# A change to a kernel

A Trainium2 kernel in raw Bass. Each change is traced through the code before it is run; then its result is given, and at the end why.

## The inputs

From the reference program:

~~~python
D_MODEL = 1024
BATCH = 1
SEQ = 256
DEPTH = 2
EPS = 1e-6
HG_HEADS = 4
HG_HEAD_DIM = 128
HG_DIM = HG_HEADS * HG_HEAD_DIM
GLA_HEADS = 4
GLA_DK = 64
GLA_DV = 128
GLA_KDIM = GLA_HEADS * GLA_DK
GLA_VDIM = GLA_HEADS * GLA_DV
GLA_RANK = 16
GLA_TAU = 16.0
LA_CHUNK = 64
NSA_HEADS = 8
NSA_KV_GROUPS = 2
NSA_REP = NSA_HEADS // NSA_KV_GROUPS
NSA_DH = 64
NSA_DIM = NSA_HEADS * NSA_DH
NSA_KV_DIM = NSA_KV_GROUPS * NSA_DH
CMP_STRIDE = 16
CMP_BLK = 2 * CMP_STRIDE
CMP_HID = 128
SLC_BLK = 64
N_SEL = 16
WIN = 512
Q_BLOCK = 128
ROPE_THETA = 500000.0
ROT_DIM = NSA_DH // 4
N_BRANCH = 3
FF_DIM = ((8 * D_MODEL // 3 + 255) // 256) * 256
IN_SPLITS = (HG_DIM, HG_DIM, HG_DIM, HG_DIM,
             GLA_KDIM, GLA_KDIM, GLA_VDIM, GLA_RANK, GLA_VDIM,
             NSA_DIM, NSA_KV_DIM, NSA_KV_DIM, NSA_KV_DIM, NSA_KV_DIM, NSA_KV_DIM, NSA_KV_DIM,
             3 * NSA_HEADS,
             N_BRANCH * D_MODEL)
IN_COLS = sum(IN_SPLITS)
CHUNK = 64
N_ODD = DEPTH // 2
def setup_inputs(seed=0):
    out = dict(first_inputs(seed))
    for name, value in second_inputs(seed + 1).items():
        if name != "x":
            out[name + "_2"] = value
    return out
def setup_inputs(seed=0):
    import zlib
    import numpy as np
    out = dict(_drawn_inputs(seed))
    spreads = {}
    factors = {'hg_lb': 2.908,
     'hg_norm_g': 4.204,
     'gla_norm_g': 3.474,
     'cmp_pos_k': 22.271,
     'pool_scale_2': 3.583,
     'rel_bias_2': 4.864,
     'ssm_conv_b_2': 5.849,
     'ssm_D_2': 3.702,
     'ssm_norm_w_2': 3.419,
     'moe_b_group_2': 17.644,
     'moe_b_expert_2': 22.626,
     'cmp_pos_v': 2.886,
     'norm2_g': 3.132}
    for name, (base, spread) in spreads.items():
        noise = np.random.default_rng([zlib.crc32(name.encode()), seed]).standard_normal(out[name].shape)
        drawn = base * np.exp(spread * noise) if base else spread * noise
        out[name] = __import__('jax').numpy.asarray(drawn.astype(out[name].dtype))
    for name, factor in factors.items():
        out[name] = (out[name] * factor).astype(out[name].dtype)
    return out
~~~

## The kernel

This version passes the check below. Parts that the changes do not touch are left out, as marked.

~~~python
from contextlib import ExitStack
import numpy as np
import concourse.bass as bass
from concourse import mybir
ALU = mybir.AluOpType
ACT = mybir.ActivationFunctionType
F32 = mybir.dt.float32
U32 = mybir.dt.uint32
AX_X = mybir.AxisListType.X
P = 128
T = 256
TT = T // P
D = 1024
KD = D // P
# ... lines 15 to 18 left out
BLOCKS = 8
UNIT = BLOCKS * P
RING = 4
BANK = 512
HG_H, HG_D = 4, 128
GLA_H, GLA_DK, GLA_DV, GLA_RANK = 4, 64, 128, 16
GLA_TAU = 16.0
NSA_H, NSA_G, NSA_DH = 8, 2, 64
CMP_STRIDE, CMP_BLK, CMP_HID = 16, 32, 128
NCMP = T // CMP_STRIDE - 1
ROT = NSA_DH // 4
# ... lines 30 to 32 left out
KF = FF // P
LEVELS = 7
CHUNK = 64
POOL_WINDOWS = (2, 4, 8, 16)
ATT_H, ATT_DH = 8, 64
# ... lines 38 to 40 left out
SSM_H, SSM_P, SSM_G, SSM_N, SSM_CONV = 32, 64, 8, 128, 4
# ... lines 42 to 46 left out
    at, out = 0, {}
# ... lines 48 to 51 left out
CONST, N_CONST = columns([
    ("ident", P), ("ones", P), ("upper", P + P), ("chunk_neg", P), ("count", 4 * 16), ("iota4", 4), ("iota8", 8),
    ("rot", P), ("cos", T), ("sin", T), ("causal_neg", 3 * P), ("cmp_neg", TT * 32), ("cmp_keep", TT * 32),
# ... lines 55 to 57 left out
PAR1, N_PAR1 = columns([
    ("norm1", KD), ("norm2", KD), ("hg_norm", HG_H), ("gla_norm", GLA_H), ("gla_b", 2), ("gla_w2", 2 * P),
    ("pos_k", 16), ("pos_v", 16), ("w2_k", P), ("w2_v", NSA_DH),
# ... lines 61 to 69 left out
_at = 0
for _n, _w in (("hq", 512), ("hf", 512), ("hi", 512), ("hog", 512), ("gq", 256), ("gk", 256), ("gv", 512),
               ("glr", 16), ("gog", 512), ("nq", 512), ("nkc", 128), ("nvc", 128), ("nks", 128), ("nvs", 128),
               ("nkw", 128), ("nvw", 128), ("ngate", 24), ("mgate", 3072)):
    IN_AT[_n] = (_at, _w)
# ... lines 75 to 81 stand in the diff
UNITS2 = [("mix_in", 16), ("mix_out", 8), ("moe0", 3 * E_N), ("ssm_in", 48), ("ssm_out", 16), ("moe1", 3 * E_N)]
N_U2 = sum(n for _, n in UNITS2)
N_UNITS = DEPTH * N_U1 + N_U2
def weight_blocks(w):
    k, n = w.shape
    return w.reshape(k // P, P, n // P, P).transpose(2, 0, 1, 3).reshape(-1, P, P)
def units_of(blocks):
    n = len(blocks) // BLOCKS
    return blocks.reshape(n, BLOCKS, P, P).transpose(0, 2, 1, 3).reshape(n, P, UNIT)
def token_major_units(w):
    k, n = w.shape
    return w.reshape(-1, 4, P, n // (2 * P), 2 * P).transpose(3, 0, 2, 1, 4).reshape(-1, P, UNIT)
def feature_columns(v):
    return v.reshape(-1, P).T
def rows(v):
    return np.broadcast_to(v.reshape(1, -1), (P, v.size))
def pack(spec, total, parts, dtype=np.float32):
    out = np.zeros((P, total), dtype)
    for name, a in parts.items():
        at, n = spec[name]
        a = a.reshape(a.shape[0], -1)
# ... lines 103 to 105 left out
def bias_of(rel):
    at = np.arange(P)[:, None] - np.concatenate([np.arange(P), np.arange(2 * P) - P])[None, :]
    return rel[:, np.clip(at, -REL, REL) + REL].transpose(1, 0, 2).reshape(P, -1)
def stream_hybrid(w_in, w1k, w1v, br_hg, br_gla, br_nsa, w_out, wg, wu, wd):
    def cols(name):
        at, n = IN_AT[name]
        return w_in[:, at:at + n]
    def twice(name):
        w = cols(name).reshape(D, NSA_G, 1, NSA_DH)
        return np.concatenate([w, w], axis=2).reshape(D, 2 * P)
    feature = lambda w: units_of(weight_blocks(w))
    misc = np.zeros((D, P), w_in.dtype)
    misc[:, 0:GLA_RANK] = cols("glr")
    misc[:, 32:32 + 24] = cols("ngate")
    gu = np.concatenate([wg.reshape(D, -1, 2 * P), wu.reshape(D, -1, 2 * P)], axis=2).reshape(D, 2 * FF)
    mgate, mix = feature(cols("mgate")), []
    for b, w in enumerate((br_hg, br_gla, br_nsa)):
        branch = feature(w)
# ... lines 124 to 131 stand in the diff
        "w1k": units_of(w1k.reshape(-1, P, CMP_HID)), "w1v": units_of(w1v.reshape(-1, P, CMP_HID)),
        "mix0": mix[:9], "mix": mix[9:], "w_out": feature(w_out), "ffn_gu": feature(gu), "ffn_d": feature(wd)})
    for name, n in UNITS1:
        assert len(parts[name]) == n, (name, len(parts[name]))
    return [parts[name] for name, n in UNITS1]
def moe_units(w1, w3, w2):
# ... lines 138 to 143 left out
    return np.concatenate(out)
def constants():
# ... lines 146 to 153 left out
    for base in (0, NSA_DH):
# ... lines 155 to 159 left out
    cos, sin = np.cos(ang).T, np.sin(ang).T
    c = np.ones((P, T), np.float32)
    s = np.zeros((P, T), np.float32)
    for base in (0, NSA_DH):
        c[base:base + half], c[base + half:base + ROT] = cos, cos
        s[base:base + half], s[base + half:base + ROT] = -sin, sin
    n = np.arange(32)
    tok = i[:, None, None] + P * np.arange(TT)[None, :, None]
    keep = ((n * CMP_STRIDE + CMP_BLK - 1)[None, None, :] <= tok) & (n < NCMP)[None, None, :]
# ... lines 169 to 175 left out
    return pack(CONST, N_CONST, {
        "ident": np.eye(P, dtype=np.float32), "ones": ones, "upper": np.concatenate([upper, ones], 1),
        "rot": rot, "cos": c, "sin": s,
        "causal_neg": np.concatenate([causal, zeros, causal], 1),
        "chunk_neg": np.where(t_ // CHUNK <= s_ // CHUNK, 0.0, NEG).astype(np.float32),
        "cmp_neg": np.where(keep, 0.0, NEG).astype(np.float32), "cmp_keep": keep.astype(np.float32),
        "count": rows(count), "iota4": rows(np.arange(4.0)), "iota8": rows(np.arange(8.0)), "level": np.concatenate(level, 1).astype(np.float32),
# ... lines 183 to 186 left out
        self.sem, self.n, self.base = sem, 0, 0
# ... lines 188 to 196 left out
class Ring:
# ... lines 198 to 203 left out
    def round_high(self, act, slot):
        return act.copy(self.high[:, slot, :], self.raw[:, slot, :])
# ... lines 206 to 208 left out
    def claim(self, n):
        return Units(self, n)
class Units:
    def __init__(self, ring, n):
        self.ring, self.first, self.n = ring, ring.place, n
# ... lines 214 to 253 left out
class Product:
    def __init__(self, units, block0, tiles, kt, banks, token_major=False):
        self.units, self.block0, self.kt, self.banks, self.token_major = units, block0, kt, banks, token_major
        self.pairs = []
# ... lines 258 to 266 left out
    def units_of(self, j):
        lo = self.block0 + 2 * j * self.kt
# ... lines 269 to 272 left out
    def wait(self, eng, j):
        eng.wait_ge(*self.pairs[j][2])
# ... lines 275 to 277 left out
    def after_read(self, eng, j):
        eng.wait_ge(self.read(j), self.pairs[j][1] + 1)
    def tensor(self, pe, x, j, only=None, ready=None):
        b, before, done, tiles = self.pairs[j]
# ... lines 282 to 316 left out
        self.ps, self.read, self.done, self.first, self.n = ps, read, done, first, n
# ... lines 318 to 323 left out
def hybrid_and_moe(nc, stream, const_in, par1_in, lb_in, par2_in, par3_in, ada_in, c_in, bias_in, x_in, out):
    with ExitStack() as everywhere:
# ... lines 326 to 331 left out
        def sb(name, shape, scope=everywhere, dt=F32):
            return scope.enter_context(nc.sbuf_tensor(name, shape, dt))
        ps = everywhere.enter_context(nc.psum_tensor("ps", [P, 8, BANK], F32))
# ... lines 335 to 352 left out
        def C(name, lo=0, n=None):
# ... lines 354 to 363 left out
        ring = Ring(stream, raw, high, low, [sem(f"raw_full{i}") for i in range(RING)], signal("unit_done"),
                    signal("high_done"), signal("unit_split"))
# ... lines 366 to 373 left out
        to_pe, to_pe2, to_act, to_act2, to_dve, to_dve2, c_ready = (
# ... lines 375 to 382 left out
        def tell(ins, count):
            return ins.then_inc(count.sem, count.one())
# ... lines 385 to 409 left out
        ring.loads = [1] * RING
        ring.high_done.n = ring.split.n = RING
# ... lines 412 to 458 left out
        def flat(a):
            return a.rearrange("p a b -> p (a b)")
# ... lines 461 to 514 left out
        class Entry:
# ... lines 516 to 565 left out
            def column(self, dve):
                dve.wait_ge(*self.at(summed, 1, 1))
                tell(dve.tensor_scalar(first_halves[:, 0, :].unsqueeze(2), ps[:, 4:4 + TT, 0:1], 1.0 / D, EPS, ALU.mult, ALU.add), variance)
# ... lines 569 to 669 left out
        hf = sb("hf", [P, HG_H, T], hybrid)
        hq = sb("hq", [P, HG_H, T], hybrid)
        fh = sb("ffn_high", [P, KF, T], hybrid, F32R)
        fl = sb("ffn_low", [P, KF, T], hybrid, F32R)
# ... lines 674 to 679 stand in the diff
        lb_now = sb("lb_now", [P, 2, HG_H], hybrid)
        def bounds_differences(dve):
            done = InOrder(dve, dve_step)
            a0, a1 = lb[:, 0:HG_H], lb[:, HG_H:2 * HG_H]
# ... lines 684 to 696 left out
        def bounds_exponentials(act):
            act.wait_ge(to_act.sem, to_act.base + 1)
            act.activation(lbw[:, 3, :], lbw[:, 1, :], ACT.Exp)
            tell(act.activation(lbw[:, 4, :], lbw[:, 2, :], ACT.Exp), to_dve)
            act.wait_ge(to_act.sem, to_act.base + 2)
# ... lines 702 to 710 stand in the diff
                self.mine = range(0)
            def take(self, n):
                self.mine = range(self.mine.stop, self.mine.stop + n)
                return self.mine
            def units(self, p):
                return list(self.pairs[p][1].units_of(self.pairs[p][2]))
# ... lines 717 to 719 left out
            def tensor(self, pe, p, only=None):
                _, prod, j = self.pairs[p]
                prod.tensor(pe, h, j, only=only)
            def early_tensor(self, pe, p, x, only, ready):
                _, prod, j = self.pairs[p]
                prod.tensor(pe, x, j, only, ready)
            def scalar(self, act, p):
                name, prod, j = self.pairs[p]
# ... lines 728 to 730 left out
                if name in ("hq", "hog", "gog"):
                    dst = {"hq": hq, "hog": hog, "gog": gog}[name]
                    acc = prod.wait(act, j)
                    act.activation(dst[:, 2 * j:2 * j + 2, :], acc.rearrange("p (m t) -> p m t", m=2), ACT.Silu) \
                        .then_inc(prod.read(j), 1)
                self.w.scalar(act, units[-1])
            def early_scalar(self, act, p):
                name, prod, j = self.pairs[p]
                for i in self.units(p):
                    self.w.scalar(act, i)
                if name == "hq":
                    prod.after_read(act, j)
                    act.activation(hq[:, 2 * j:2 * j + 2, :], hq[:, 2 * j:2 * j + 2, :], ACT.Silu)
            def early_vector(self, dve, p, row):
                name, prod, j = self.pairs[p]
# ... lines 746 to 749 left out
                dst = {"hf": hf, "hq": hq}[name]
                dve.tensor_tensor(dst[:, 2 * j:2 * j + 2, :], acc3, row, ALU.mult).then_inc(prod.read(j), 1)
                self.w.vector(dve, units[-1])
            def vector(self, dve, p):
                name, prod, j = self.pairs[p]
# ... lines 755 to 757 left out
                if name not in ("hq", "hog", "gog"):
# ... lines 759 to 762 left out
                        ins = dve.tensor_copy(glr[32:32 + 24, :], acc[32:32 + 24, 0:T])
                    elif name == "gq":
                        ins = dve.tensor_scalar(gq[:, :, :], acc3, GLA_DK ** -0.5, None, ALU.mult)
                    elif name in ("hi", "gv", "nvsw"):
# ... lines 767 to 773 stand in the diff
                self.w.vector(dve, units[-1])
        def entry_buffers(name, scope):
            return (sb(f"early_high_{name}", [P, KD, T], scope, F32R), sb(f"early_low_{name}", [P, KD, T], scope, F32R),
                    sb(f"staged_{name}", [P, 2, 2, T], scope))
        def project(proj, n, entry):
# ... lines 779 to 801 left out
        def prepare_hgrn(layer, proj, n):
            c, dist = W[:, 1, :], W[:, 2, :]
            c3, dist3 = (a.rearrange("p (h t) -> p h t", h=HG_H) for a in (c, dist))
            mine = proj.take(n)
            with new_block() as block:
# ... lines 807 to 815 left out
                def _(dve):
# ... lines 817 to 819 left out
                    tell(dve.tensor_copy(dist, flat(hf[:, :, :])), to_act)
                    dve.wait_ge(to_dve.sem, to_dve.base + 1)
                    done(dve.scalar_tensor_tensor(c, flat(hf[:, :, :]), 0.0, dist, ALU.min, ALU.subtract))
# ... lines 823 to 825 left out
                    tell(dve.tensor_tensor(flat(hk[:, :, :]), c, flat(hf[:, :, :]), ALU.subtract), to_act)
# ... lines 827 to 831 left out
                    for h in range(HG_H):
                        dve.scalar_tensor_tensor(hf[:, h, :], c3[:, h, :], lb_now[:, 0, h:h + 1], dist3[:, h, :],
# ... lines 834 to 837 left out
                def _(act):
# ... lines 839 to 841 left out
                    act.activation(flat(hk[:, :, :]), flat(hk[:, :, :]), ACT.Exp)
# ... lines 843 to 845 left out
        def prepare_gla(proj, n):
            mine = proj.take(n)
            with new_block() as block:
# ... lines 849 to 864 left out
                def _(dve):
# ... lines 866 to 875 left out
                    tell(dve.tensor_copy(W[:, 2, 0:2 * T], flat(gg[:, :, :])), to_act)
                    dve.wait_ge(to_dve2.sem, to_dve2.base + 1)
                    done(dve.scalar_tensor_tensor(flat(gg[:, :, :]), flat(gg[:, :, :]), 0.0, W[:, 2, 0:2 * T],
# ... lines 879 to 881 left out
                def _(act):
                    for p in mine:
                        proj.scalar(act, p)
                    log_sigmoid_tail(act, W[:, 2, 0:2 * T], (to_act.sem, to_act.base + 1), to_dve2)
        rstd_ready, rstd_spread, blocks_laid = signal("head_rstd_ready"), signal("head_rstd_spread"), signal("blocks_laid")
        def linear_attention(q, k, v, g, tiles, dk, gate, gain, branch, proj, plan, n_tail):
# ... lines 888 to 914 left out
            with new_block() as block:
# ... lines 916 to 919 left out
                def _(dve):
# ... lines 921 to 930 left out
                    def exponents(lv):
                        if lv >= 2:
                            dve.wait_ge(to_pe.sem, to_pe.base + lv - 1)
# ... lines 934 to 989 left out
                    for h in range(4):
                        cols = slice(h % 2 * T, (h % 2 + 1) * T)
# ... lines 992 to 1012 left out
                def _(act):
# ... lines 1014 to 1031 left out
                    act.wait_ge(to_pe.sem, to_pe.base + LAST)
# ... lines 1033 to 1045 left out
                def _(pe):
                    for step in range(LAST + 1):
                        if step:
                            pe.wait_ge(to_pe.sem, to_pe.base + step)
# ... lines 1050 to 1052 left out
                        for h in range(4):
# ... lines 1054 to 1058 left out
                            for t in range(TT):
# ... lines 1060 to 1066 left out
                                for j in range(P // CHUNK):
                                    lo = j * CHUNK
# ... lines 1069 to 1100 left out
        def attention(block, items, q_of, k_of, add_of, weight_of, small, prob, turned, values, act_after,
                      dve_after, beside=None):
            parts = ((0, P), (P, 3 * P))
            @block.tensor
            def _(pe):
                def score(i):
                    if i >= 2:
                        pe.wait_ge(to_pe.sem, to_pe.base + i - 1)
# ... lines 1109 to 1128 left out
            def _(dve):
                done = InOrder(dve, dve_step)
                def rows_max(i):
# ... lines 1132 to 1137 left out
                    dve.wait_ge(to_pe.sem, to_pe.n)
# ... lines 1139 to 1142 left out
                def normalise(i):
# ... lines 1144 to 1148 left out
                    for t, (lo, hi) in enumerate(parts):
                        ins = dve.tensor_scalar(prob[i % 2][:, lo:hi], prob[i % 2][:, lo:hi], s[:, 6 + t:7 + t], None,
# ... lines 1151 to 1161 left out
            def _(act):
                def exponentials(i):
                    s = small[:, i % 2, :]
                    act.wait_ge(to_act.sem, to_act.base + i + 1)
                    for t, (lo, hi) in enumerate(parts):
                        ins = act.activation(prob[i % 2][:, lo:hi], prob[i % 2][:, lo:hi], ACT.Exp,
# ... lines 1168 to 1170 left out
                for i in range(items):
# ... lines 1172 to 1177 left out
                    tell(act.copy(turned(i), ps[:, 6 + i % 2, 0:3 * P]), pt_ready)
                act_after(act, items)
        class Mix:
# ... lines 1181 to 1184 left out
            def claim(self, turns):
                w, base = ring.claim(3 * turns), len(self.gate)
                for n in range(turns):
                    self.gate.append(Product(w, 3 * n * BLOCKS, 2, KD, mix_banks))
                    self.branch.append(Product(w, (3 * n + 2) * BLOCKS, 2, 4, mix_banks))
                    self.units += [(w, 3 * n + c) for c in range(3)]
# ... lines 1191 to 1197 left out
            def sig(self, n):
                return flat(hf[:, n % 2 * 2:n % 2 * 2 + 2, :])
# ... lines 1200 to 1215 left out
            def vector(self, dve, p):
                n, c = divmod(p, 3)
                w, i = self.units[p]
                if c == 2:
# ... lines 1220 to 1222 left out
                    m = flat((hk, hog)[j // 2][:, j % 2 * 2:j % 2 * 2 + 2, :])
                    if b == 0:
                        dve.scalar_tensor_tensor(m, self.sig(n), 1.0, acc, ALU.add, ALU.mult).then_inc(self.branch[n].read(0), 1)
                    else:
                        part = flat(hq[:, j % 2 * 2:j % 2 * 2 + 2, :])
# ... lines 1228 to 1241 left out
        def rope(mix, turns):
            mine = mix.take(turns)
            with new_block() as block:
                @block.sync
                def _(sp):
                    mix.sync(sp)
                @block.scalar
                def _(act):
                    for p in mine:
# ... lines 1251 to 1259 stand in the diff
                        mix.tensor(pe, p)
                @block.vector
# ... lines 1262 to 1275 stand in the diff
                        mix.vector(dve, p)
        def compress(w, mix, turns):
            cols = 2 * NCMP + 2
            win = [W[:, i, 0:16 * cols].rearrange("p (j c) -> p j c", c=cols) for i in range(2)]
            at, _ = PAR1["pos_k"]
            mine = mix.take(turns)
            with new_block() as block:
# ... lines 1283 to 1287 left out
                def _(dve):
                    for i, src in enumerate((qk[:, 4:6, :], vc[:, :, :])):
                        for half in range(2):
                            r = slice(half * NSA_DH, (half + 1) * NSA_DH)
                            for g in range(NSA_G):
                                first = src[r, g, 0:T].rearrange("p (n j two) -> p two j n", j=8, two=2)[:, half, :, :]
                                c = slice(g * NCMP, (g + 1) * NCMP)
                                dve.tensor_copy(win[i][r, 0:8, c], first[:, :, 0:NCMP])
                                dve.tensor_copy(win[i][r, 8:16, c], first[:, :, 1:NCMP + 1])
                        pos = par1[:, layer, at + 16 * i:at + 16 * (i + 1)]
                        tell(dve.tensor_copy(win[i][:, :, 2 * NCMP:cols], pos.unsqueeze(2).broadcast_to([P, 16, 2])),
# ... lines 1299 to 1301 left out
                    for i in range(2):
                        dve.wait_ge(to_dve.sem, to_dve.base + i + 1)
                        tell(dve.tensor_tensor(both[i][:, :, cols:2 * cols], win[i],
                                               both[i][:, :, 0:cols].bitcast(F32), ALU.subtract), to_pe)
                    for p in mine[2:]:
                        mix.vector(dve, p)
                    for i in range(2):
# ... lines 1309 to 1311 left out
                        s = W[:, 2, 64 * i:64 * i + cols]
                        done(dve.tensor_copy(s, ps[:, 4 + i, cols:2 * cols]))
                        done(dve.tensor_tensor(s, s, ps[:, 4 + i, 0:cols], ALU.add))
                        tell(dve.tensor_copy(cstat[:, 0, i:i + 1], s[:, cols - 1:cols]), to_act)
                        w.vector(dve, 2 * i + 1)
                    dve.wait_ge(to_dve.sem, to_dve.base + 3)
                    dve.tensor_copy(kcd[:, :], ps[:, 6, 0:2 * NCMP])
                    for i in range(4):
                        dve.tensor_copy(vcm[32 * i:32 * i + NCMP, :], ps[32 * i:32 * i + NCMP, 7, 0:NSA_G * NSA_DH])
                @block.tensor
                def _(pe):
                    for p in mine:
                        mix.tensor(pe, p)
                    for i in range(2):
                        pe.wait_ge(to_pe.sem, to_pe.base + i + 1)
                        halves = [w.arrived(pe, 2 * i + u) for u in range(2)]
# ... lines 1328 to 1337 stand in the diff
                    pe.matmul(ps[:, 6, 0:2 * NCMP], P1("w2_k", layer), hid[:, 0, :], start=True, stop=True)
                    for i in range(4):
                        for g in range(NSA_G):
                            ins = pe.matmul(ps[32 * i:32 * i + NCMP, 7, g * NSA_DH:(g + 1) * NSA_DH],
                                            hid[:, 1, g * NCMP:(g + 1) * NCMP], P1("w2_v", layer), start=True, stop=True,
                                            tile_position=(0, 32 * i))
                    tell(ins, to_dve)
                @block.scalar
                def _(act):
                    for p in mine[:2]:
                        mix.scalar(act, p)
                    for i in range(2):
                        act.wait_ge(to_act.sem, to_act.base + i + 1)
                        tell(act.copy(both[i][:, :, 0:cols], win[i]), to_dve)
                    for p in mine[2:]:
                        mix.scalar(act, p)
                    for i in range(2):
                        w.scalar(act, 2 * i)
                        act.wait_ge(to_act.sem, to_act.base + i + 3)
                        tell(act.activation(hid[:, i, :], W[:, 2, 64 * i:64 * i + 2 * NCMP], ACT.Gelu_apprx_tanh,
                                            bias=cstat[:, 0, i:i + 1]), to_pe2)
                        w.scalar(act, 2 * i + 1)
                    act.activation(flat(gates[:, :, :]), flat(gates[:, :, :]), ACT.Sigmoid)
# ... lines 1361 to 1366 stand in the diff
                    .broadcast_to([P, TT, NSA_H, n])
            def over_keys(a, n):
                return a.rearrange("p (t h) -> p t h", t=TT).unsqueeze(3).broadcast_to([P, TT, NSA_H, n])
            mine = mix.take(turns)
            with new_block() as block:
                @block.sync
                def _(sp):
                    mix.sync(sp)
                @block.tensor
# ... lines 1376 to 1384 stand in the diff
                        mix.tensor(pe, p)
                    pe.wait_ge(prob_ready.sem, prob_ready.base + 1)
                    for i in range(4):
                        ins = pe.transpose(ps[:, 6, i * P:(i + 1) * P], W[:, 1, i * P:(i + 1) * P], ident)
                    tell(ins, pt_done)
                @block.vector
                def _(dve):
# ... lines 1392 to 1401 stand in the diff
                                           ALU.max))
                    tell(dve.tensor_tensor(pc[:, :, :, 0:NCMP], pc[:, :, :, 0:NCMP], over_keys(cstat[:, 1, :], NCMP),
                                           ALU.subtract), to_act)
                    dve.wait_ge(to_dve.sem, to_dve.base + 1)
                    done(dve.tensor_reduce(cstat[:, 2, :].rearrange("p (t h) -> p t h", t=TT), pc[:, :, :, 0:NCMP], AX_X,
# ... lines 1407 to 1411 left out
                    done(dve.tensor_tensor(pc, pc, over_heads("cmp_keep", 32), ALU.mult))
                    tell(dve.tensor_tensor(pc, pc, over_keys(cstat[:, 3, :], 32), ALU.mult), prob_ready)
                    dve.wait_ge(pt_done.sem, pt_done.base + 1)
                    dve.tensor_copy(W[:, 2, 0:BANK], ps[:, 6, :])
# ... lines 1416 to 1418 left out
                def _(act):
                    act.wait_ge(to_act.sem, to_act.base + 1)
                    tell(act.activation(W[:, 1, 0:BANK], W[:, 1, 0:BANK], ACT.Exp, scale=NSA_DH ** -0.5), to_dve)
                    for p in mine:
                        mix.scalar(act, p)
        def sparse_attention(mix, turns):
            sqf = flat(sq[:, :, :])
            turned = lambda i: sqf[:, i % 4 * BANK:i % 4 * BANK + 3 * P]
            prob = [W[:, 0, 0:3 * P], W[:, 0, BANK:BANK + 3 * P]]
            gate4 = gates[:, :, :].rearrange("p t (h k) -> p t h k", k=3)
            def values(pe, i):
# ... lines 1430 to 1432 left out
                g, lo, c32 = h // 4, h % 2 * NSA_DH, 32 * (h % 4)
                pe.wait_ge(pt_ready.sem, pt_ready.base + i + 1)
                for t in range(TT):
                    o = ps[lo:lo + NSA_DH, h // 4, h // 2 % 2 * T + t * P:h // 2 % 2 * T + (t + 1) * P]
                    pe.matmul(o, vcm[c32:c32 + NCMP, g * NSA_DH:(g + 1) * NSA_DH],
                              ptc[c32:c32 + NCMP, 2 * t + h // 4, :], start=True, stop=False, tile_position=(c32, lo))
                    for b in range(2):
                        for s in range(t + 1):
                            ins = pe.matmul(o, vsw[:, s, b * P + g * NSA_DH:b * P + (g + 1) * NSA_DH],
                                            turned(2 * h + b)[:, (t + s) * P:(t + s + 1) * P], start=False,
                                            stop=(b == 1 and s == t))
                tell(ins, pv_done)
            def act_after(act, i):
                if 4 <= i < 2 * NSA_H:
                    act.wait_ge(pv_done.sem, pv_done.base + (i - 4) // 2 + 1)
                if i == 2 * NSA_H:
                    act.wait_ge(pv_done.sem, pv_done.base + NSA_H)
                    for m in range(2):
                        ins = act.copy(flat(yh[:, 2, 2 * m:2 * m + 2, :]), ps[:, m, :])
                    tell(ins, to_dve2)
            def dve_after(dve):
                dve.wait_ge(to_dve2.sem, to_dve2.base + 1)
                for m in range(2):
                    dve.tensor_tensor(flat(yl[:, 2, 2 * m:2 * m + 2, :]), ps[:, m, :],
                                      flat(yh[:, 2, 2 * m:2 * m + 2, :]).bitcast(F32), ALU.subtract)
            mix.take(turns)
            with new_block() as block:
# ... lines 1460 to 1467 stand in the diff
        c_loaded = sem("c_loaded")
        ada_used = signal("ada_used")
        class Modulation:
            def __init__(self, turn, lo, n, scope):
                self.turn, self.lo, self.n = turn, lo, n
                self.rows = sb(f"ada_rows_{turn}", [P, 2, D], scope)
                self.c = sb(f"c_act_{turn}", [P, D], scope)
                self.dealt = self.loads = 0
            def sync(self, sp, upto):
                if self.loads == 0:
                    sp.dma_start(self.c[:, :], c_in).then_inc(c_loaded, 16)
                for i in range(self.loads, min(upto + 2, self.n)):
                    self.loads = i + 1
                    if i >= 2:
                        sp.wait_ge(ada_used.sem, self.lo + i - 1)
                    sp.dma_start(self.rows[:, i % 2, :], ada_in[self.lo + i, :, :]).then_inc(ada_full[i % 2], 16)
# ... lines 1484 to 1486 left out
            def vector(self, dve, upto):
                for i in range(self.dealt, min(upto, self.n)):
                    if i == 0:
                        dve.wait_ge(c_ready.sem, c_ready.base + 1)
                    row = self.lo + i
# ... lines 1492 to 1501 left out
        mh, ml = (flat_tiles[:, 0:KD, :] for flat_tiles in (fh, fl))
        def round_mix(act, j):
            act.wait_ge(mixed.sem, mixed.base + j + 1)
            tell(act.activation(mh[:, 2 * j:2 * j + 2, :], (hk, hog)[j // 2][:, j % 2 * 2:j % 2 * 2 + 2, :],
                                ACT.Copy, scale=0.5), mix_rounded)
        def split_mix(dve, j):
            dve.wait_ge(mix_rounded.sem, mix_rounded.base + j + 1)
            tell(dve.scalar_tensor_tensor(ml[:, 2 * j:2 * j + 2, :], (hk, hog)[j // 2][:, j % 2 * 2:j % 2 * 2 + 2, :], 0.5,
# ... lines 1510 to 1514 left out
        def feed_forward(mix, turns, out, w, prod, mods, down, entry, entry2, proj):
            mine = mix.take(turns)
            sqf = flat(sq[:, :, :])
# ... lines 1518 to 1523 left out
            with new_block() as block:
# ... lines 1525 to 1551 left out
                def _(act):
# ... lines 1553 to 1557 left out
                    def early(act, j):
# ... lines 1559 to 1564 left out
                        else:
# ... lines 1566 to 1568 left out
                            tell(act.copy(flat(fh[:, 2 * i:2 * i + 2, :]), buf(i)), to_dve)
                    entry.scalar(act, out, early)
                    mods.scalar(act)
                    for i in range(EARLY // 2, KF // 2):
# ... lines 1573 to 1580 left out
                        tell(act.copy(flat(fh[:, 2 * i:2 * i + 2, :]), buf(i)), to_dve)
# ... lines 1582 to 1588 left out
                def _(dve):
# ... lines 1590 to 1610 left out
                    def low_part(dve, i):
                        dve.wait_ge(to_dve.sem, to_dve.base + i + 1)
                        tell(dve.tensor_tensor(flat(fl[:, 2 * i:2 * i + 2, :]), buf(i),
                                               flat(fh[:, 2 * i:2 * i + 2, :]).bitcast(F32), ALU.subtract), to_act)
# ... lines 1615 to 1635 left out
        for layer in range(DEPTH):
# ... lines 1637 to 1642 left out
            branches = ExitStack()
            hk = sb(f"hk_{layer}", [P, HG_H, T], branches)
            hv = sb(f"hv_{layer}", [P, TT, 512], branches)
            hog = sb(f"hog_{layer}", [P, 4, T], branches)
            gq = sb(f"gq_{layer}", [P, 2, T], branches)
            gk = sb(f"gk_{layer}", [P, 2, T], branches)
            gv = sb(f"gv_{layer}", [P, TT, 512], branches)
# ... lines 1650 to 1656 stand in the diff
            scores = sb(f"scores_{layer}", [P, 8, CHUNK], branches)
            cross = W[:, 1, 0:BANK].rearrange("p (h t) -> p h t", h=4)
            cstat = sb(f"cstat_{layer}", [P, 4, 16], branches)
            kcd = sb(f"kcd_{layer}", [P, 2 * NCMP], branches)
            vcm = sb(f"vcm_{layer}", [P, NSA_G * NSA_DH], branches)
            hid = sb(f"hid_{layer}", [P, 2, 2 * NCMP], branches)
            pc = W[:, 1, 0:BANK].rearrange("p (t h n) -> p t h n", t=TT, h=NSA_H)
            ptc = W[:, 2, 0:BANK].rearrange("p (i t) -> p i t", i=4)
            prepare_hgrn(layer, proj, 3)
            linear_attention(hq, hk, hv, hf, HG_H, HG_D, hog, P1("hg_norm", layer), 0, proj,
# ... lines 1667 to 1673 stand in the diff
            windows = ring.claim(4)
            mix.claim(mix.turns - 3)
            rope(mix, 1)
            compress(windows, mix, 2)
            compressed_probabilities(mix, 1)
            sparse_attention(mix, 4)
            branches.close()
# ... lines 1681 to 1685 left out
            gu = ring.claim(2 * KF)
            gu_product = Product(gu, 0, 2 * KF, KD, banks)
            down = Residual(22, KF, (fh, fl))
# ... lines 1689 to 1715 left out
        class Pooling:
            def __init__(self, u, mean, cath, catl):
                self.u, self.mean, self.cath, self.catl = u, mean, cath, catl
                self.w = ring.claim(4)
# ... lines 1720 to 1742 left out
            def window(self, dve, d):
                done = InOrder(dve, dve_step)
                u, mean, s = self.u, self.mean, 1 << d
                src, dst = u[:, 0 if d == 0 else 1 + (d - 1) % 2, :, :], u[:, 1 + d % 2, :, :]
                dve.tensor_tensor(dst[:, d:4, s:T], src[:, d:4, s:T], src[:, d:4, 0:T - s], ALU.add)
                done(dve.tensor_copy(dst[:, d:4, 0:s], src[:, d:4, 0:s]))
                win = dst[:, d, :]
# ... lines 1750 to 1753 left out
            def scalar_after(self, act):
                for d in range(4):
                    act.wait_ge(pool_scaled.sem, pool_scaled.base + d + 1)
                    tell(act.copy(self.cath[:, d, :], self.mean[:, 0, d, :]), pool_high)
# ... lines 1758 to 1766 left out
        def pool_and_chunk_attention():
# ... lines 1768 to 1777 left out
            w = ring.claim(12)
            prods = [Product(w, 4 * BLOCKS * i, 4, KD, banks, token_major=(i == 2)) for i in range(3)]
            with new_block() as block:
# ... lines 1781 to 1803 left out
                def _(act):
                    act.dma_start(flat(bias[:, :, :]), bias_in).then_inc(bias_loaded, 16)
# ... lines 1806 to 1809 left out
            turned = lambda i: sqf[:, i % 4 * BANK:i % 4 * BANK + 3 * P]
            def head_out(hd, lo, n):
                return ps[lo:lo + n, hd // 4, hd // 2 % 2 * T:(hd // 2 % 2 + 1) * T]
            def values(pe, hd):
                lo = hd % 2 * ATT_DH
# ... lines 1815 to 1851 left out
        def route(dve, l, between):
            done = InOrder(dve, dve_step)
            parts = [0]
# ... lines 1855 to 1862 left out
            def wide(a, n):
                return a.broadcast_to([P, TT, n])
# ... lines 1865 to 1908 left out
        def mixture(l):
# ... lines 1910 to 1924 left out
            with new_block() as block:
# ... lines 1926 to 1932 left out
                def _(pe):
# ... lines 1934 to 1966 left out
                    for s in range(E_N + LAG):
# ... lines 1968 to 1974 left out
                        if s == LAG - 1:
                            pe.wait_ge(to_pe.sem, to_pe.base + 1)
# ... lines 1977 to 2093 left out
        def mamba():
# ... lines 2095 to 2123 left out
            with new_block() as block:
# ... lines 2125 to 2128 left out
                def _(pe):
# ... lines 2130 to 2134 left out
                    def running_sums():
# ... lines 2136 to 2139 left out
                        two = [flat(a2[:, t, :, :]) for t in range(TT)]
# ... lines 2141 to 2251 left out
            with new_block() as block:
# ... lines 2253 to 2256 left out
                def _(pe):
# ... lines 2258 to 2270 left out
                    def outputs(h):
                        ct, lo = h // 2, h % 2 * SSM_P
# ... lines 2273 to 2276 left out
                        cols = slice(h * SSM_P, (h + 1) * SSM_P)
# ... lines 2278 to 2478 left out
def kernel(x, norm1_g, w_in, hg_lb, hg_norm_g, gla_w2, gla_b, gla_norm_g, cmp_pos_k, cmp_pos_v,
# ... lines 2480 to 2486 left out
    A = np.asarray
# ... lines 2488 to 2492 left out
    feature = lambda w: units_of(weight_blocks(A(w)))
# ... lines 2494 to 2533 left out
~~~

## The check

Each version is built for the chip and then run in the instruction-level simulator with its race detector on. The run must end, and the outputs must be finite and agree with the reference within bounds. A version can fail by a data race, a semaphore race, a deadlock, NaN or inf, wrong values, a read of memory that it has not written, or a refusal by the build. The simulator fills memory that was never written with NaN and refuses most reads of bytes that still belong to an earlier tile.

## Change 1, to the kernel above

~~~diff
--- before.py
+++ after.py
@@ -75,7 +75,7 @@
     _at += _w
 IN_COLS = _at
 UNITS1 = [("hf", 4), ("hq", 4), ("hi", 4), ("hog", 4), ("gq", 2), ("gk", 2), ("gv", 4), ("misc", 1), ("gog", 4),
-          ("nkc", 2), ("nvc", 2), ("nks", 2), ("nkw", 2), ("nq", 4), ("nvsw", 2), ("mix0", 9), ("w1k", 2),
+          ("nkc", 2), ("nvc", 2), ("nkk", 2), ("nq", 4), ("nvsw", 2), ("mix0", 9), ("w1k", 2),
           ("w1v", 2), ("mix", 27), ("w_out", 8), ("ffn_gu", 44), ("ffn_d", 22)]
 N_U1 = sum(n for _, n in UNITS1)
 LAG = 5
@@ -124,8 +124,10 @@
         for j in range(KD // 2):
             mix += [mgate[8 * b + 2 * j:8 * b + 2 * j + 2], branch[j:j + 1]]
     mix = np.concatenate(mix)
-    parts = {n: feature(cols(n)) for n in ("hf", "hq", "gq", "gk", "nq", "hog", "gog")}
-    parts.update({n: feature(twice(n)) for n in ("nkc", "nvc", "nks", "nkw")})
+    parts = {n: feature(cols(n)) for n in ("hf", "hq", "gq", "gk", "hog", "gog")}
+    parts.update({n: feature(twice(n)) for n in ("nkc", "nvc")})
+    by_group = cols("nq").reshape(D, NSA_G, NSA_H // NSA_G, NSA_DH).transpose(0, 2, 1, 3).reshape(D, NSA_H * NSA_DH)
+    parts.update({"nq": feature(by_group), "nkk": feature(np.concatenate([cols("nks"), cols("nkw")], axis=1))})
     parts.update({
         "hi": token_major_units(cols("hi")), "gv": token_major_units(cols("gv")),
         "misc": feature(misc), "nvsw": token_major_units(np.concatenate([cols("nvs"), cols("nvw")], axis=1)),
@@ -674,6 +676,9 @@
         yh, yl = (a[:, 0:12, :].rearrange("p (b c) t -> p b c t", b=3) for a in (fh, fl))
         gg = stat[:, 0:2, :]
         both = [flat(a[:, 12:20, :])[:, 0:16 * 2 * (2 * NCMP + 2)].rearrange("p (j c) -> p j c", j=16) for a in (fh, fl)]
+        def wide(i, j):
+            at = j * 2 * (2 * NCMP + 2)
+            return flat((fh, fl)[i][:, 12:22, :])[:, at:at + T]
         lbw = sb("lbw", [P, 6, HG_H], hybrid)
         ln_lb = sb("ln_lb", [P, DEPTH, HG_H], hybrid)
         ln_1m = sb("ln_1m", [P, DEPTH, HG_H], hybrid)
@@ -702,9 +707,9 @@
             tell(act.activation(lbw[:, 0, :], lbw[:, 5, :], ACT.Ln), to_dve)
         class Projections:
             def __init__(self):
-                self.w = ring.claim(sum(n for _, n in UNITS1[:15]))
+                self.w = ring.claim(sum(n for _, n in UNITS1[:14]))
                 self.pairs, at = [], 0
-                for name, n in UNITS1[:15]:
+                for name, n in UNITS1[:14]:
                     prod = Product(self.w, at * BLOCKS, n, KD, banks, name in ("hi", "gv", "nvsw"))
                     self.pairs += [(name, prod, j) for j in range((n + 1) // 2)]
                     at += n
@@ -767,7 +772,7 @@
                         dst = {"hi": hv, "gv": gv, "nvsw": vsw}[name]
                         ins = dve.tensor_copy(dst[:, :, j * 2 * P:(j + 1) * 2 * P], acc3)
                     else:
-                        dst = {"hf": hf, "gk": gk, "nkc": qk[:, 4:6, :], "nks": qk[:, 6:8, :], "nkw": qk[:, 8:10, :],
+                        dst = {"hf": hf, "gk": gk, "nkc": qk[:, 4:6, :], "nkk": qk[:, 6:8, :],
                                "nq": qk[:, 0:4, :], "nvc": vc}[name]
                         ins = dve.tensor_copy(dst[:, 2 * j:2 * j + 2, :], acc3)
                     ins.then_inc(prod.read(j), 1)
@@ -1251,9 +1256,7 @@
                         mix.scalar(act, p)
                 @block.tensor
                 def _(pe):
-                    for j in range(5):
-                        if j == 4:
-                            pe.wait_ge(to_pe.sem, to_pe.base + 1)
+                    for j in range(4):
                         tell(pe.matmul(ps[:, 4 + j % 4, :], C("rot"), flat(qk[:, 2 * j:2 * j + 2, :]), start=True,
                                        stop=True), to_dve)
                     for p in mine:
@@ -1262,14 +1265,11 @@
                 def _(dve):
                     done = InOrder(dve, dve_step)
                     cos, sin = (C(n).unsqueeze(1).broadcast_to([P, 2, T]) for n in ("cos", "sin"))
-                    for j in range(5):
+                    for j in range(4):
                         x = qk[:, 2 * j:2 * j + 2, :]
                         turned = W[:, j % 2, 0:BANK].rearrange("p (m t) -> p m t", m=2)
                         dve.wait_ge(to_dve.sem, to_dve.base + j + 1)
-                        ins = dve.tensor_tensor(turned, ps[:, 4 + j % 4, :].rearrange("p (m t) -> p m t", m=2), sin,
-                                                ALU.mult)
-                        if j == 0:
-                            tell(ins, to_pe)
+                        dve.tensor_tensor(turned, ps[:, 4 + j % 4, :].rearrange("p (m t) -> p m t", m=2), sin, ALU.mult)
                         done(dve.tensor_tensor(x, x, cos, ALU.mult))
                         done(dve.tensor_tensor(x, x, turned, ALU.add))
                     for p in mine:
@@ -1328,10 +1328,8 @@
                         for j in range(2 * BLOCKS):
                             at = j % BLOCKS * P
                             wh, wl = (a[:, at:at + P] for a in halves[j // BLOCKS])
-                            pe.matmul(ps[:, 4 + i, 0:2 * cols], wh, both[i][:, j, :], start=(j == 0), stop=False,
-                                      skip_group_check=True)
-                            ins = pe.matmul(ps[:, 4 + i, 0:cols], wl, both[i][:, j, 0:cols], start=False,
-                                            stop=(j == 2 * BLOCKS - 1), skip_group_check=True)
+                            pe.matmul(ps[:, 4 + i, 0:T], wh, wide(i, j), start=(j == 0), stop=False)
+                            ins = pe.matmul(ps[:, 4 + i, 0:T], wl, wide(i, j), start=False, stop=(j == 2 * BLOCKS - 1))
                             if j % BLOCKS == BLOCKS - 1:
                                 ins.then_inc(ring.unit_done.sem, 1)
                     pe.wait_ge(to_pe2.sem, to_pe2.base + 2)
@@ -1361,6 +1359,9 @@
         def query_half(h, buf, t):
             lo = h % 2 * NSA_DH
             return buf[lo:lo + NSA_DH, h // 2, t * P:(t + 1) * P]
+        def group_query(h, t):
+            lo = h // 4 * NSA_DH
+            return qk[lo:lo + NSA_DH, h % 4, t * P:(t + 1) * P]
         def compressed_probabilities(mix, turns):
             def over_heads(name, n):
                 return C(name).rearrange("p (t n) -> p t n", t=TT)[:, :, 0:n].unsqueeze(2) \
@@ -1376,9 +1377,9 @@
                 def _(pe):
                     for t in range(TT):
                         for h in range(NSA_H):
-                            lo, g = h % 2 * NSA_DH, h // 4
-                            at = t * P + h // 2 * 32
-                            ins = pe.matmul(ps[:, 4 + h % 2, at:at + NCMP], query_half(h, qk, t),
+                            g, lo = h // 4, h // 4 * NSA_DH
+                            at = t * P + h % 4 * 32
+                            ins = pe.matmul(ps[:, 4 + g, at:at + NCMP], group_query(h, t),
                                             kcd[lo:lo + NSA_DH, g * NCMP:(g + 1) * NCMP], start=True, stop=True)
                     tell(ins, score_done)
                     for p in mine:
@@ -1392,10 +1393,10 @@
                     done = InOrder(dve, dve_step)
                     done(dve.memset(W[:, 1, 0:BANK], 0.0))
                     dve.wait_ge(score_done.sem, score_done.base + 1)
-                    pairs = pc.rearrange("p t (h two) n -> p t h two n", two=2)
+                    pairs = pc.rearrange("p t (g h) n -> p t g h n", g=NSA_G)
                     for i in range(2):
                         s4 = ps[:, 4 + i, 0:T].rearrange("p (t h n) -> p t h n", t=TT, h=NSA_H // 2)
-                        ins = dve.tensor_tensor(pairs[:, :, :, i, 0:NCMP], s4[:, :, :, 0:NCMP],
+                        ins = dve.tensor_tensor(pairs[:, :, i, :, 0:NCMP], s4[:, :, :, 0:NCMP],
                                                 over_heads("cmp_neg", NCMP)[:, :, 0:NSA_H // 2, :], ALU.add)
                     done(ins)
                     done(dve.tensor_reduce(cstat[:, 1, :].rearrange("p (t h) -> p t h", t=TT), pc[:, :, :, 0:NCMP], AX_X,
@@ -1460,8 +1461,8 @@
                 @block.sync
                 def _(sp):
                     mix.sync(sp)
-                attention(block, 2 * NSA_H, lambda i, t: query_half(i // 2, qk, t),
-                          lambda i, n: qk[i // 2 % 2 * NSA_DH:(i // 2 % 2 + 1) * NSA_DH, 6 + 2 * (i % 2) + i // 8, 0:n],
+                attention(block, 2 * NSA_H, lambda i, t: group_query(i // 2, t),
+                          lambda i, n: qk[i // 8 * NSA_DH:(i // 8 + 1) * NSA_DH, 6 + i % 2, 0:n],
                           lambda i: C("causal_neg"), lambda i: gate4[:, :, i // 2, 1 + i % 2],
                           small, prob, turned, values, act_after, dve_after, mix)
         ada_full = [sem(f"ada_full{i}") for i in range(2)]
@@ -1650,7 +1651,7 @@
             glr = sb(f"glr_{layer}", [P, T], branches)
             gates = sb(f"gates_{layer}", [P, TT, 24], branches)
             gog = sb(f"gog_{layer}", [P, 4, T], branches)
-            qk = sb(f"qk_{layer}", [P, 10, T], branches)
+            qk = sb(f"qk_{layer}", [P, 8, T], branches)
             vc = sb(f"vc_{layer}", [P, 2, T], branches)
             vsw = sb(f"vsw_{layer}", [P, TT, 2 * P], branches)
             W = sb(f"W_{layer}", [P, 3, 4 * T], branches)
@@ -1667,7 +1668,7 @@
                              [[(0, None)], [(1, None)], [(2, 0)], [(2, 1)], [(3, 0)], [(3, 1)], [(4, 0)], [(4, 1)], [(5, None)]], 2)
             prepare_gla(proj, 1)
             linear_attention(gq, gk, gv, gg, GLA_H * GLA_DK // P, GLA_DK, gog, P1("gla_norm", layer), 1, proj,
-                             [[(0, None)], [(1, 0)], [(1, 1)], [(2, 0)], [(2, 1)], [(3, 0)], [(3, 1)], [], [(4, None)]], 1)
+                             [[(0, None)], [(1, 0)], [(1, 1)], [(2, 0)], [(2, 1)], [], [], [], [(3, None)]], 1)
             assert proj.mine.stop == len(proj.pairs)
             mix = Mix()
             mix.claim(3)
~~~

### Trace

1. The hunks, in order.
 - `UNITS1`: `nks`, `nkw` (2+2 units) become `nkk` (2). `N_U1` falls by 2.
 - `stream_hybrid`: `nq` columns reordered by group; `nkk` is `nks` beside `nkw`, no longer doubled.
 - New `wide(i, j)`: 256 columns of `fh` or `fl`, starting at chunk 12.
 - `Projections`: `[:15]` becomes `[:14]`; `vector` sends `nkk` to `qk[:, 6:8]`.
 - `rope`: five rounds become four; the `to_pe` tell and wait go; banks 4..7.
 - `compress`: matmuls 256 wide into banks 4 and 5; `skip_group_check` dropped.
 - `group_query`, `compressed_probabilities`: heads split by group over banks 4 and 5.
 - `sparse_attention`: new query and key slices.
 - `qk` shrinks from 10 to 8 chunks; the second plan has one pair fewer.

2. Units and pairs. The fourteen names `hf hq hi hog gq gk gv misc gog nkc nvc nkk nq nvsw` have 4,4,4,4,2,2,4,1,4,2,2,2,4,2 units, 41 in all. With `(n + 1) // 2` they make 2+2+2+2+1+1+2+1+2+1+1+1+2+1 = 21 pairs, against 22 before. The second plan's highest index falls from 4 to 3, so one pair fewer is asked for. Each split pair, 1 and 2, has halves 0 and 1, and 0 and 3 are whole. The plan keeps nine steps and the last pair stays in the last step. The body consuming the plan is left out, but these counts agree with `assert proj.mine.stop == len(proj.pairs)`.

3. Packed weights. `nkk` is 1024 by 256: 8 times 2 blocks, or 2 units. `nq` stays 1024 by 512, or 4 units. The loop over `UNITS1` fetches `parts[name]`, and `nkk` and `nq` are both set in `parts.update`. The length assertion holds.

4. Does the head layout agree on both sides? `by_group` has shape (D, 4, 2, 64) after the transpose, so chunk r holds head r on partitions 0..63 and head 4+r on 64..127. `group_query(5, t)` gives lo 64, chunk 1: head 5. Key item i = 2h+b uses partitions from `i // 8 * 64`, which is h//4, and chunk 6+b; `nks` fills chunk 6 and `nkw` chunk 7, with group g at 64g. Item 0 reads partitions 0..63 of chunk 6, item 7 reads 0..63 of chunk 7, and item 15 reads 64..127 of chunk 7. Query and key start on the same partition every time, so the layouts match.

5. `rope`. Rounds j = 0..3 cover chunks 0..7: queries, both `nkc` chunks, `nkk`. The cosine and sine tables are filled for bases 0 and 64. Four matmuls fill banks 4, 5, 6, 7 once each, so the old wait before reusing bank 4 has no subject. Vector waits 1, 2, 3, 4 on `to_dve`, met by four tells. The unsignalled `turned` multiply is followed by the `done` multiply before its reader; Vector is in order. The tell and its sole wait leave together.

6. `compressed_probabilities`. Head 0 at t=0 writes bank 4 column 0; head 3 bank 4 column 96; head 7 at t=1 bank 5 column 224 to 238. Row tile 0 always writes bank 4 and row tile 64 always bank 5, so the two row tiles never share a bank, which the Trainium skill's PSUM page forbids at one time. The view `p t (g h) n` with index i selects heads 4i..4i+3 as `s4` stores them. `kcd` is copied across all partitions and its half lo is read for group g, as its duplicate halves were read before by `h % 2`. No fault here.

7. `compress`, arithmetic. NCMP = 15, so `cols` = 32 and one block j occupies 64 elements in `both`: 0..31 high, 32..63 low. `at = j * 64`, so columns 0..63 of `wide(i, j)` are exactly block j. `both[0]` lies in `fh` and `both[1]` in `fl`, as `wide` selects. The high weights give high and low parts as before. The low weights now also multiply the low part, adding a small correct term to columns 32..63. Vector sums columns 0..31 and 32..63, so used values agree. One 256-column fp32 output fits a 2 KiB bank, and start is set only at j = 0. Both matmuls now name one region.

8. What do columns 64..255 read? For j = 0 they read blocks 1..3, all written before the `to_pe` tell of that i. For j = 12, elements 768..1023 end exactly at the end of `both`, which has 16*64 = 1024. For j = 13 the slice is 832..1087; for j = 14, 896..1151; for j = 15, 960..1215. Bounds hold: KF = 2816/128 = 22, and chunks 12..21 give 2560 elements.

9. Who writes elements 1024..1215, that is chunk 16, columns 0..191, of `fh` and `fl`? `both` stops at 1024. `yh` and `yl` take chunks 0..11. `mh` and `ml` take chunks 0..7. The printed writes to higher chunks are `fh[:, 2 * i:2 * i + 2, :]` and `fl[...]` in `feed_forward`, which follows `compress` in the layer. `early_high` and `early_low` are separate tensors. The diff adds no memset. In layer 1 those bytes hold layer 0's feed-forward values, finite and ordered by blocks. In layer 0 no printed line has written them. Left-out lines in `linear_attention` or the setup could, but none printed does.

10. Consequence in layer 0. At i = 0, j = 13, the tensor engine reads `fh` elements 1024..1087, never written and filled with NaN. PSUM columns 192..255 of bank 4 become NaN, and by j = 15 columns 64..255 are. Vector reads only columns 0..63, so the numbers do not travel further: matmul output columns depend only on their own moving columns. The outputs would stay finite. The check nonetheless names a read of unwritten memory as a failure of itself, and the operand plainly contains such bytes. Step 7's agreement of used columns does not remove that read.

11. Remaining places. `qk` with 8 chunks has highest index 7 in `6 + i % 2`, in the `rope` slice 6:8, and in `nkk`. `compress` still reads 4:6. Ring slots shift by two units per layer, with host list and claims shifting together. SBUF use falls by 2 KiB per partition.

12. Weighing: relayout, pair counts and semaphore counts close. The first fault on every schedule is the layer 0 read by `wide(0, 13)` of unwritten `fh` bytes. It escapes only if a left-out line filled chunk 16, or if NaN in unused columns is tolerated. The forecast is a read of never-written memory at the compression matmul.

Verdict before the run: it reads memory that it has not written, or goes out of bounds (chance of passing: 33 in 100).

### Result

The version read memory that it had not written, or went out of bounds.

~~~text
RuntimeError: Attempt to read data for sbuf tensor ffn_high (id: 24) accessed memory that's partially uninitialized
~~~

## Trying a fix

Steps 9 and 10 found it: `ffn_high` is `fh`, and "partially uninitialized" fits `wide(0, 13)`, set off by the new 256-column operand. A repair must write elements 1024..1215 of `fh` and `fl` before `to_pe`; Scalar's copy preceding each tell does so while keeping the width.

~~~diff
--- before.py
+++ after.py
@@ -1347,4 +1347,5 @@
                     for i in range(2):
                         act.wait_ge(to_act.sem, to_act.base + i + 1)
+                        act.copy((fh, fl)[i][:, 16, 0:3 * CHUNK], W[:, i, 0:3 * CHUNK])
                         tell(act.copy(both[i][:, :, 0:cols], win[i]), to_dve)
                     for p in mine[2:]:
~~~

Scalar already waits for all 512 window elements, so the source is written. The extra copy precedes the copy that tells Vector, which then tells the tensor engine. It fills chunk 16, columns 0..191, in both tensors; those values reach only unused PSUM columns. No semaphore count or allocation changes. The remaining risk is a later fault hidden by this read, in the regrouped heads or left-out code, which seems smaller than the chance of closure. Chance of passing: 87 in 100.

The patched version passed the check.

The message and the run confirm that the tail of `fh` was what the check refused, and that nothing else that the check refuses is left once both tails are filled; the message does not name `fl`, whose tail by step 9 was unwritten too; the patched version was not run on a chip. The patch ends the read of unwritten bytes and keeps the 256-column matmuls. It changes no column that Vector reads, so it only satisfies the check. Writing the tail was not the only possible repair, as the try's "must" has it: a moving slice that stops at the end of its block would also end the read (not run). The patch adds two copies on Scalar in each layer, one before each telling copy. Layer 1 repeats them, although by step 9 its tail already holds values; filling both tails once before the layer loop should do (not run). That the Vector tell reaches `to_act` rests on a left-out line.

## Why change 1 failed

The rule that decides is the check's own: a matmul's moving operand may contain no bytes that were never written, even where the outputs computed from them are never used. Before the change the moving operand stopped at `2 * cols`, the end of each block, so the last block ended with `both`.

A chip would not be harmed: by the Trainium skill's TensorE page one column of the moving operand enters per cycle and yields its own output column, so stray values would stay in columns 64..255 (not run).

The trace in hindsight. Steps 8 and 9 decided it, with the ends of the slices set against the writers of chunk 16. Step 10's "PSUM columns 192..255 of bank 4 become NaN" did not happen: the simulator stopped at the read. Its finding that the used columns stay clean stands in the code. The message settles both doubts of step 12: no left-out line had filled the tail of `fh`, and unused columns gave no pardon. The pass of the patched version bears out the counts of steps 2 and 5, which rested partly on left-out lines.

To carry over. When a matmul's moving slice is widened past the columns later used, compare the end element of every slice, the last block's above all, with what has been written before its first read, since unused output columns still need initialized inputs in this check.
